# A change to a kernel

A Trainium2 kernel in Tile for eight cores. Each change is traced through the code before it is run; then its result is given, and at the end why.

## The inputs

From the reference program:

~~~python
D_MODEL = 1024
BATCH = 1
SEQ = 512
DEPTH = 1
CHUNK = 64
N_META = 16
META_PAD = CHUNK - N_META
Q_BLOCK = 128
FOX_HEADS = 8
FOX_HEAD_DIM = 64
FOX_WIDTH = FOX_HEADS * FOX_HEAD_DIM
GDN_HEADS = 8
GDN_HEAD_DIM = 64
GDN_WIDTH = GDN_HEADS * GDN_HEAD_DIM
GDN_CONV = 4
D_FF = 2816
FFN_CONV = 3
IN_SPLITS = (3 * FOX_WIDTH, FOX_HEADS, 3 * GDN_WIDTH, GDN_WIDTH, GDN_HEADS, GDN_HEADS, 2 * D_MODEL)
IN_WIDTH = 3 * FOX_WIDTH + FOX_HEADS + 4 * GDN_WIDTH + 2 * GDN_HEADS + 2 * D_MODEL
RMS_EPS = 1e-6
NEG_INF = -1e30
kernel_name = "hybrid_fox_gdn_convffn_meta"
_first_inputs = setup_float32
_narrow_inputs = setup_float32
~~~

The reference program's inputs, by name, type and shape, before any split over the cores:

~~~text
x: bfloat16 [1, 512, 1024]
meta_tokens: bfloat16 [16, 1024]
w_in: bfloat16 [1, 1024, 5656]
fgt_bias: bfloat16 [1, 8]
gdn_conv_w: bfloat16 [1, 4, 1536]
gdn_a_log: bfloat16 [1, 8]
gdn_dt_bias: bfloat16 [1, 8]
gdn_norm_w: bfloat16 [1, 64]
gate_bias: bfloat16 [1, 2048]
w_branch_fox: bfloat16 [1, 512, 1024]
w_branch_gdn: bfloat16 [1, 512, 1024]
w_out: bfloat16 [1, 1024, 1024]
norm_mix_w: bfloat16 [1, 1024]
norm_ffn_w: bfloat16 [1, 1024]
ffn_w_up: bfloat16 [1, 1024, 5632]
ffn_conv_w: bfloat16 [1, 3, 5632]
ffn_conv_b: bfloat16 [1, 5632]
ffn_w_down: bfloat16 [1, 2816, 1024]
norm_final_w: bfloat16 [1024]
~~~

## The kernel

This version passes the check below.

~~~python
import numpy as np
import ml_dtypes
from concourse import mybir
import concourse.bass as bass
BF = mybir.dt.bfloat16
F = mybir.dt.float32
AF = mybir.ActivationFunctionType
OP = mybir.AluOpType
GROUPS = [list(range(8))]
EPS = 1e-6
NEG = -1e30
P = 106
NB = 5
T = P * NB
HALF = [(0, 3), (3, 2)]
KA = 6
LEVELS = (2, 4, 8, 16, 32, 64)
def input_shard_spec():
    return {}
def _consts():
    i = np.arange(128)
    p, f = i[:, None], i[None, :]
    ident = (p == f).astype(np.float32)
    blocks = [np.where(f > p, NEG, 0.0),
              np.where(f < p, NEG, 0.0),
              -(((p % 2 == 0) & (f == p + 1)).astype(np.float32))]
    for b in LEVELS:
        m = (((p // b) % 2 == 1) & (f // b == p // b - 1)).astype(np.float32)
        blocks.append(-m.T)
    eye = np.zeros((128, 448))
    eye[0:32, 96:128] = np.eye(32)
    eye[32:64, 320:352] = np.eye(32)
    blocks.append(eye)
    cb = np.concatenate(blocks, 1).astype(ml_dtypes.bfloat16)
    triu = (p <= f).astype(np.float32)
    stril = (p > f).astype(np.float32)
    quad = (p % 32 == f % 32).astype(np.float32)
    cf = np.concatenate([triu, stril, quad], 1).astype(ml_dtypes.bfloat16)
    return ident.astype(ml_dtypes.bfloat16), cb, cf
def kernel(tc, ins, outs, dbg=None):
    nc = tc.nc
    out = outs[0]
    V, S, G, PE, SP = nc.vector, nc.scalar, nc.gpsimd, nc.tensor, nc.sync
    ci_np, cb_np, cf_np = _consts()
    ci_d = nc.inline_tensor(ci_np, name="ci_tab")
    cb_d = nc.inline_tensor(cb_np, name="cb_tab")
    cf_d = nc.inline_tensor(cf_np, name="cf_tab")
    pid = SP.partition_id()
    with tc.sbuf_pool(name="sb", bufs=1) as sb, tc.sbuf_pool(name="wk", bufs=2) as wk, \
            tc.psum_pool(name="pp", bufs=6) as pp, tc.psum_pool(name="pq", bufs=1) as pq:
        def ps(shape, dt=F, name="ps"):
            return pp.tile(shape, dt, tag="ps", name=name)
        def mm(o, l, r, start=True, stop=True):
            PE.matmul(o, l, r, start=start, stop=stop, skip_group_check=True)
        x = ins["x"][0]
        meta = ins["meta_tokens"]
        w_in = ins["w_in"][0]
        identb_t = sb.tile([128, 128], BF, name="identb")
        cb = sb.tile([128, cb_np.shape[1]], BF, name="cb")
        cfb = sb.tile([128, 384], BF, name="cfb")
        identf_t = sb.tile([128, 128], F, name="identf")
        cf = sb.tile([128, 384], F, name="cf")
        S.dma_start(out=identb_t[:], in_=ci_d[:, :])
        junkA = sb.tile([128, 1024], BF, name="junkA")
        wz = sb.tile([128, 128], BF, name="wz")
        V.memset(wz[:], 0.0)
        xt = [sb.tile([P, 1024], BF, name=f"xt{b}") for b in range(NB)]
        V.memset(xt[4][96:P, :], 0.0)
        SP.dma_start(out=xt[0][0:16], in_=meta[:, :])
        SP.dma_start(out=xt[0][16:P], in_=x[0:90, :])
        for b in range(1, NB):
            n = min(P, 528 - b * P)
            SP.dma_start(out=xt[b][0:n], in_=x[b * P - 16:b * P - 16 + n, :])
        prowm = sb.tile([8, 128], BF, name="prowm")
        S.dma_start(out=prowm[:], in_=ins["norm_mix_w"][0].rearrange("(k p) -> k p", p=128))
        prow = sb.tile([32, 192], BF, name="prow")
        V.memset(prow[:], 0.0)
        def wload(name, cols):
            n = sum(c[1] for c in cols)
            t = sb.tile([128, 8, n], BF, name=name)
            o = 0
            for off, c in cols:
                SP.dma_start(out=t[:, :, o:o + c], in_=w_in[:, bass.ds(off, c)].rearrange("(k p) c -> p k c", p=128))
                o += c
            return t
        w_gqk = wload("w_gqk", [(pid * 64 + 1544, 64), (pid * 64 + 1544 + 512, 64)])
        w_nat = wload("w_nat", [(pid + 3592, 1), (pid + 3600, 1), (pid + 1536, 1), (pid * 64 + 3080, 64), (pid * 64 + 1024, 64)])
        hs = sb.tile([128, 4], BF, name="hs")
        V.memset(hs[:], 0.0)
        SP.dma_start(out=prow[0:4, :].rearrange("t (i c) -> t i c", i=3), in_=ins["gdn_conv_w"][0].rearrange("t (i c) -> t i c", i=3)[:, :, bass.ds(pid * 64, 64)])
        w_vq = wload("w_vq", [(pid * 64 + 1544 + 1024, 64), (pid * 64, 64)])
        SP.dma_start(out=hs[:, 2:3], in_=ins["gdn_dt_bias"][:, bass.ds(pid, 1)].partition_broadcast(128))
        SP.dma_start(out=hs[:, 3:4], in_=ins["gdn_a_log"][:, bass.ds(pid, 1)].partition_broadcast(128))
        SP.dma_start(out=hs[:, 0:1], in_=ins["fgt_bias"][:, bass.ds(pid, 1)].partition_broadcast(128))
        SP.dma_start(out=cfb[:], in_=cf_d[:, :])
        SP.dma_start(out=cb[:], in_=cb_d[:, :])
        w_fk = wload("w_fk", [(pid * 64 + 512, 64)])
        nw = sb.tile([128, 64], BF, name="nw")
        SP.dma_start(out=nw[:], in_=ins["gdn_norm_w"][0:1, :].partition_broadcast(128))
        xown = sb.tile([66, 1024], BF, name="xown")
        for hf in range(2):
            SP.dma_start(out=xown[hf * 32:hf * 32 + 32], in_=x[bass.ds(pid * 32 + hf * 256, 32), :])
        SP.dma_start(out=xown[64:66], in_=meta[14:16, :])
        SP.dma_start(out=prow[8:16, 0:128], in_=ins["norm_ffn_w"][0].rearrange("(k p) -> k p", p=128))
        SP.dma_start(out=prow[16:32, 0:128], in_=ins["gate_bias"][0].rearrange("(k p) -> k p", p=128))
        w_gate = [[sb.tile([128, 4, 1024], BF, name=f"w_gate{i}{kh}", tag=f"big{2 * i + kh}") for kh in range(2)] for i in range(2)]
        for i in range(2):
            for k in range(0, 8, 2):
                SP.dma_start(out=w_gate[i][k // 4][:, k % 4:k % 4 + 2], in_=w_in[k * 128:(k + 2) * 128, 3608 + 1024 * i:4632 + 1024 * i].rearrange("(k p) c -> p k c", p=128))
        w_br = []
        for nm in ("w_branch_fox", "w_branch_gdn"):
            t = sb.tile([128, 4, 1024], BF, name=nm)
            SP.dma_start(out=t[:], in_=ins[nm][0].rearrange("(p e) c -> p e c", e=4))
            w_br.append(t)
        w_o = [sb.tile([128, 4, 1024], BF, name=f"w_o{kh}") for kh in range(2)]
        for k in range(0, 8, 2):
            SP.dma_start(out=w_o[k // 4][:, k % 4:k % 4 + 2], in_=ins["w_out"][0][k * 128:(k + 2) * 128].rearrange("(k p) c -> p k c", p=128))
        w_up = [sb.tile([128, 8, 352], BF, name=f"w_up{g}") for g in range(2)]
        for g in range(2):
            for k in range(0, 8, 4):
                SP.dma_start(out=w_up[g][:, k:k + 4], in_=ins["ffn_w_up"][0][k * 128:(k + 4) * 128, bass.ds(pid * 352 + g * 2816, 352)].rearrange("(k p) c -> p k c", p=128))
        KR = [128, 128, 96]
        prow2 = sb.tile([24, 128], BF, name="prow2")
        V.memset(prow2[:], 0.0)
        fw, fb = ins["ffn_conv_w"][0], ins["ffn_conv_b"]
        for g in range(2):
            for k in range(3):
                r0 = g * 12 + k * 4
                SP.dma_start(out=prow2[r0:r0 + 3, 0:KR[k]], in_=fw[:, bass.ds(pid * 352 + g * 2816 + k * 128, KR[k])])
                SP.dma_start(out=prow2[r0 + 3:r0 + 4, 0:KR[k]], in_=fb[:, bass.ds(pid * 352 + g * 2816 + k * 128, KR[k])])
        w_dn = sb.tile([128, 3, 1024], BF, name="w_dn")
        SP.dma_start(out=w_dn[:, 0:2], in_=ins["ffn_w_down"][0][bass.ds(pid * 352, 256), :].rearrange("(k p) c -> p k c", p=128))
        SP.dma_start(out=w_dn[0:96, 2], in_=ins["ffn_w_down"][0][bass.ds(pid * 352 + 256, 96), :])
        wfb = sb.tile([128, 256], BF, name="wfb")
        nf = ins["norm_final_w"].rearrange("(c n) -> c n", c=4)
        for q in range(4):
            SP.dma_start(out=wfb[q * 32:(q + 1) * 32], in_=nf[q:q + 1, :].partition_broadcast(32))
        identb = identb_t[:]
        foxm = cb[:, 0:128]
        maskT = cb[:, 128:256]
        m1T = cb[:, 256:384]
        mT = [cb[:, 384 + 128 * i:512 + 128 * i] for i in range(6)]
        esel = cb[0:64, 1152:1600]
        V.tensor_copy(identf_t[:], identb)
        identf = identf_t[:]
        triu = cf[:, 0:128]
        stril = cf[:, 128:256]
        quadm = cf[:, 256:384]
        onesf = sb.tile([128, 128], F, name="onesf")
        V.memset(onesf[:], 1.0)
        onesb = sb.tile([128, 1], BF, name="onesb")
        V.memset(onesb[:], 1.0)
        nhalf = sb.tile([128, 8], F, name="nhalf")
        V.memset(nhalf[:], -0.5)
        phalf = sb.tile([128, 8], F, name="phalf")
        V.memset(phalf[:], 0.5)
        cst = sb.tile([128, 4], F, name="cst")
        V.memset(cst[:, 1:2], 1.0)
        junkV = sb.tile([128, 1024], BF, name="junkV")
        hTa = [sb.tile([128, KA, n * P], BF, name=f"hTa{h}") for h, (b0, n) in enumerate(HALF)]
        hTb = [sb.tile([128, 8 - KA, n * P], BF, name=f"hTb{h}") for h, (b0, n) in enumerate(HALF)]
        def hTk(h, k):
            return hTa[h][:, k] if k < KA else hTb[h][:, k - KA]
        ss = [sb.tile([P, n], F, name=f"ss{h}") for h, (b0, n) in enumerate(HALF)]
        rstd = [sb.tile([P, n], F, name=f"rstd{h}") for h, (b0, n) in enumerate(HALF)]
        rbc = [sb.tile([128, n * P], F, name=f"rbc{h}") for h, (b0, n) in enumerate(HALF)]
        mixw_t = sb.tile([128, 8], F, name="mixw")
        mixw = mixw_t[:]
        def mixload():
            ptm = ps([128, 8], BF, "ptm")
            PE.transpose(ptm[:], prowm[:], identb[0:8, 0:8])
            V.tensor_copy(mixw_t[:], ptm[:])
        def blk(h, j):
            b = HALF[h][0] + j
            p = ps([128, KA, P], BF, "xT")
            p2 = ps([128, 8 - KA, P], BF, "xT2")
            for k in range(8):
                PE.transpose(p[:, k] if k < KA else p2[:, k - KA], xt[b][:, k * 128:(k + 1) * 128], identb[0:P, 0:P])
            V.tensor_tensor(hTa[h][:, :, j * P:(j + 1) * P], p[:, 0:KA], mixw[:, 0:KA].unsqueeze(2).to_broadcast([128, KA, P]), OP.mult)
            for k in range(KA, 8):
                S.activation(hTb[h][:, k - KA, j * P:(j + 1) * P], p2[:, k - KA], AF.Copy, scale=mixw[:, k:k + 1])
        def sqs(h, j):
            b = HALF[h][0] + j
            acc = ss[h][:, j:j + 1]
            if b % 2 == 0:
                S.activation(junkA[0:P, :], xt[b][:], AF.Square, accum_out=acc)
            else:
                V.tensor_tensor_reduce(junkV[0:P, :], xt[b][:], xt[b][:], 1.0, 0.0, OP.mult, OP.add, acc)
        def stat(h):
            n = HALF[h][1]
            V.tensor_scalar(ss[h][:], ss[h][:], 1.0 / 1024, EPS, OP.mult, OP.add)
            G.tensor_tensor(rstd[h][:], ss[h][:], nhalf[0:P, 0:n], OP.pow)
        def rbcs(h):
            n = HALF[h][1]
            pr = ps([128, n * P], F, "pr")
            for j in range(n):
                mm(pr[:, j * P:(j + 1) * P], rstd[h][:, j:j + 1].to_broadcast([P, 128]), identf[0:P, 0:P])
            S.copy(rbc[h][:], pr[:])
        def proj(w, h, M, lo=0):
            n = HALF[h][1] * P
            p = ps([128, n], F, "proj")
            for k in range(8):
                mm(p[lo:lo + M], w[:, k, :], hTk(h, k), start=k == 0, stop=k == 7)
            return p
        uqk = [sb.tile([128, 3 + n * P], BF, name=f"uqk{h}") for h, (b0, n) in enumerate(HALF)]
        uvq = [sb.tile([128, 3 + n * P], BF, name=f"uvq{h}") for h, (b0, n) in enumerate(HALF)]
        V.memset(uqk[0][:, 0:3], 0.0)
        V.memset(uvq[0][:, 0:3], 0.0)
        def evac(u, h, p):
            n = HALF[h][1] * P
            V.tensor_tensor(u[h][:, 3:3 + n], p[:], rbc[h][:], OP.mult)
            if h == 0:
                V.tensor_copy(u[1][:, 0:3], u[0][:, 3 * P:3 * P + 3])
        nall = sb.tile([P, NB, 131], F, name="nall")
        znat = nall[:, :, 3:67]
        vnat = sb.tile([P, NB, 64], BF, name="vnat")
        fba = nall
        def nat(h):
            b0, n = HALF[h]
            for j in range(n):
                b = b0 + j
                p = ps([P, 131], F, "nat")
                for k in range(8):
                    mm(p[:], hTk(h, k)[:, j * P:(j + 1) * P], w_nat[:, k, :], start=k == 0, stop=k == 7)
                V.tensor_scalar(nall[:, b], p[:], rstd[h][:, j:j + 1], None, OP.mult)
        hsf = sb.tile([128, 4], F, name="hsf")
        y = sb.tile([P, NB, 2], F, name="y")
        e1 = sb.tile([P, NB, 2], F, name="e1")
        A_ = sb.tile([128, 1], F, name="A_")
        beta = sb.tile([P, NB], F, name="beta")
        sp = sb.tile([P, NB, 2], F, name="sp")
        g = sb.tile([P, NB], F, name="g")
        spf = sb.tile([P, NB], F, name="spf")
        def soft():
            V.tensor_scalar(y[:, :, 0], fba[:, :, 2], hsf[0:P, 0:1], -1.0, OP.add, OP.mult)
            V.tensor_scalar(y[:, :, 1], fba[:, :, 1], hsf[0:P, 2:3], None, OP.add)
            S.activation(e1[:], y[:], AF.Abs)
            S.activation(e1[:], e1[:], AF.Exp, scale=-1.0)
            S.activation(A_[:], hsf[:, 3:4], AF.Exp)
            S.activation(beta[:], fba[:, :, 0], AF.Tanh, scale=0.5)
            S.activation(e1[:], e1[:], AF.Ln, bias=cst[0:P, 1:2])
        def soft1():
            V.scalar_tensor_tensor(sp[:], y[:], 0.0, e1[:], OP.max, OP.add)
            V.tensor_scalar(g[:], sp[:, :, 1], A_[0:P], -1.0, OP.mult, OP.mult)
            for h, (b0, n) in enumerate(HALF):
                V.tensor_tensor(gl_[h][:], stril[0:P, 0:P].unsqueeze(1).to_broadcast([P, n, P]),
                                g[:, b0:b0 + n].unsqueeze(2).to_broadcast([P, n, P]), OP.mult)
            G.tensor_scalar(beta[:], beta[:], 0.5, 0.5, OP.mult, OP.add)
            G.tensor_copy(spf[:], sp[:, :, 0])
        pgs = []
        def decay_mm():
            pg = ps([P, 2, NB], F, "pg")
            mm(pg[:, 0], triu[0:P, 0:P], g[:])
            mm(pg[:, 1], onesf[0:P, 0:P], g[:])
            pgs.append(pg)
        ge = sb.tile([P, 3, NB], F, name="ge")
        e = sb.tile([P, 3, NB], F, name="e")
        def decay():
            pg = pgs[0]
            V.tensor_copy(ge[:, 0], pg[:, 0])
            V.tensor_copy(ge[:, 2], pg[:, 1])
            V.tensor_tensor(ge[:, 1], ge[:, 2], ge[:, 0], OP.subtract)
            S.activation(e[:], ge[:], AF.Exp)
        DT = [sb.tile([P, n, P], F, name=f"DT{h}") for h, (b0, n) in enumerate(HALF)]
        gl_ = [sb.tile([P, n, P], F, name=f"gl{h}") for h, (b0, n) in enumerate(HALF)]
        def dts(h):
            b0, n = HALF[h]
            W = ps([P, n, P], F, "W")
            mm(W[:], identb[0:P, 0:P], maskT[0:P, 0:P].unsqueeze(1).to_broadcast([P, n, P]), True, False)
            for i in range(n):
                mm(W[:, i], gl_[h][:, i], triu[0:P, 0:P], False, i == n - 1)
            return lambda: S.activation(DT[h][:], W[:], AF.Exp)
        par = sb.tile([128, 8], F, name="par")
        cdq = [sb.tile([128, 128], BF, name=f"cdq{j}") for j in range(4)]
        cdv = [sb.tile([64, 64], BF, name=f"cdv{j}") for j in range(4)]
        def cwts():
            pt = ps([128, 2, 4], BF, "pt")
            PE.transpose(pt[:, 0], prow[0:4, 0:128], identb[0:4, 0:4])
            PE.transpose(pt[0:64, 1], prow[0:4, 128:192], identb[0:4, 0:4])
            V.tensor_copy(par[:, 0:4], pt[:, 0])
            V.tensor_copy(par[0:64, 4:8], pt[0:64, 1])
            for j in range(4):
                V.tensor_scalar(cdq[j][:], identb, par[:, j:j + 1], None, OP.mult)
            for j in range(4):
                S.activation(cdv[j][:], identb[0:64, 0:64], AF.Copy, scale=par[0:64, 4 + j:5 + j])
        kvT = [sb.tile([128, n * P], BF, name=f"kvT{h}") for h, (b0, n) in enumerate(HALF)]
        qT = [sb.tile([64, n * P], BF, name=f"qT{h}") for h, (b0, n) in enumerate(HALF)]
        sqk = [sb.tile([64, n * P], BF, name=f"sqk{h}") for h, (b0, n) in enumerate(HALF)]
        sqq = [sb.tile([64, n * P], BF, name=f"sqq{h}") for h, (b0, n) in enumerate(HALF)]
        def conv(h, kv):
            n = HALF[h][1] * P
            if kv:
                p = ps([128, n], F, "conv")
                for j in range(4):
                    mm(p[0:64], cdq[j][:, 64:128], uqk[h][:, j:j + n], j == 0, j == 3)
                for j in range(4):
                    mm(p[64:128], cdv[j][:], uvq[h][0:64, j:j + n], j == 0, j == 3)
                d, M = kvT[h], 128
            else:
                p = ps([64, n], F, "convq")
                for j in range(4):
                    mm(p[:], cdq[j][:, 0:64], uqk[h][:, j:j + n], j == 0, j == 3)
                d, M = qT[h], 64
            th = wk.tile([128, 3 * P], F, name="th")
            def fin_():
                S.activation(th[0:M, 0:n], p[:], AF.Tanh, scale=0.5)
                V.scalar_tensor_tensor(d[:], th[0:M, 0:n], 1.0, p[:], OP.add, OP.mult)
                if kv:
                    V.tensor_tensor(sqk[h][:], d[0:64], d[0:64], OP.mult)
                else:
                    S.activation(sqq[h][:], d[0:64], AF.Square)
            return fin_
        zs = sb.tile([P, NB, 64], F, name="zs")
        nwf = sb.tile([128, 64], F, name="nwf")
        dd = [dict(), dict()]
        def gdn(h):
            b0, n = HALF[h]
            r = dd[h]
            def t_(shape, dt, name):
                return sb.tile(shape, dt, name=f"{name}_{h}")
            def ck(t, i):
                return t[:, i * P:(i + 1) * P]
            def bcm(m):
                return m[0:P, 0:P].unsqueeze(1).to_broadcast([P, n, P])
            css = ps([P, 2, 4], F, "css")
            for i in range(n):
                mm(css[:, 0, i:i + 1], ck(sqk[h], i), onesb[0:64, :])
            KK = ps([P, n, P], F, "KK")
            for i in range(n):
                kk = ck(kvT[h], i)[0:64]
                mm(KK[:, i], kk, kk)
            c = t_([P, n], F, "c")
            kn = t_([P, n], F, "kn")
            V.tensor_scalar(kn[:], css[:, 0, 0:n], 4e-6, None, OP.add)
            V.reciprocal(c[:], kn[:])
            V.tensor_tensor(c[:], c[:], beta[:, b0:b0 + n], OP.mult)
            yield
            NT = t_([P, n, P], BF, "NT")
            for i in range(n):
                V.scalar_tensor_tensor(NT[:, i], KK[:, i], c[:, i:i + 1], DT[h][:, i], OP.mult, OP.mult)
            pn = ps([P, n, 128], BF, "pn")
            for i in range(n):
                PE.transpose(pn[:, i], ck(kvT[h], i), identb)
            U = wk.tile([P, n, P], BF, name=f"U{h}")
            V.tensor_tensor(U[:], NT[:], bcm(m1T), OP.mult)
            V.tensor_tensor(U[:], U[:], bcm(identb), OP.add)
            NmT = []
            for li in range(6):
                t = t_([P, n, P], BF, f"NmT{li}")
                (V if li < 2 else G).tensor_tensor(t[:], NT[:], bcm(mT[li]), OP.mult)
                NmT.append(t)
            G.tensor_tensor(kn[:], kn[:], phalf[0:P, 0:n], OP.pow)
            yield
            pT0 = ps([P, n, P], BF, "pT0")
            for i in range(n):
                PE.transpose(pT0[:, i], U[:, i], identb[0:P, 0:P])
            Tt = wk.tile([P, n, P], BF, name=f"T{h}")
            S.copy(Tt[:], pT0[:])
            yield
            kvn = t_([P, n, 128], BF, "kvn")
            S.copy(kvn[:], pn[:])
            for li in range(6):
                pX = ps([P, n, P], F, "pX")
                for i in range(n):
                    mm(pX[:, i], NmT[li][:, i], Tt[:, i])
                X = wk.tile([P, n, P], BF, name=f"X{h}")
                if h == 0:
                    V.tensor_copy(X[:], pX[:])
                else:
                    S.copy(X[:], pX[:])
                yield
                last = li == 5
                pU = ps([P, n, P], F, "pU")
                for i in range(n):
                    mm(pU[:, i], X[:, i], U[:, i])
                if not last:
                    pT = ps([P, n, P], F, "pT")
                    mm(pT[:], identb[0:P, 0:P], Tt[:], True, False)
                    for i in range(n):
                        mm(pT[:, i], U[:, i], X[:, i], False, i == n - 1)
                    Tt = wk.tile([P, n, P], BF, name=f"T{h}")
                    S.copy(Tt[:], pT[:])
                Un = wk.tile([P, n, P], BF, name=f"U{h}")
                V.tensor_tensor(Un[:], pU[:], U[:], OP.add)
                U = Un
                if li == 0:
                    rhs = t_([P, n, 128], BF, "rhs")
                    kt = t_([P, n, 64], BF, "kt")
                    ce = t_([P, 3, n], F, "ce")
                    V.tensor_scalar(ce[:, 0], kn[:], 0.5, None, OP.mult)
                    V.tensor_scalar(ce[:, 1], e[:, 0, b0:b0 + n], -1.0, None, OP.mult)
                    V.tensor_tensor(ce[:, 2], c[:], e[:, 1, b0:b0 + n], OP.mult)
                    def bce(i):
                        return ce[:, i].unsqueeze(2).to_broadcast([P, n, 64])
                    G.tensor_tensor(rhs[:, :, 0:64], kvn[:, :, 64:128], bce(0), OP.mult)
                    G.tensor_tensor(rhs[:, :, 64:128], kvn[:, :, 0:64], bce(1), OP.mult)
                    G.tensor_tensor(kt[:], kvn[:, :, 0:64], bce(2), OP.mult)
                if li == 3:
                    KQ = ps([P, n, P], F, "KQ")
                    for i in range(n):
                        mm(KQ[:, i], ck(kvT[h], i)[0:64], ck(qT[h], i))
                    AT = t_([P, n, P], BF, "AT")
                    for i in range(n):
                        V.scalar_tensor_tensor(AT[:, i], KQ[:, i], c[:, i:i + 1], DT[h][:, i], OP.mult, OP.mult)
                if li == 4:
                    css = ps([P, 4], F, "cssq")
                    for i in range(n):
                        mm(css[:, i:i + 1], ck(sqq[h], i), onesb[0:64, :])
                    qe = t_([P, n], F, "qe")
                    V.tensor_scalar(qe[:], css[:, 0:n], 64e-6, 64 * 4e-12, OP.mult, OP.add)
                if last:
                    r["U"] = U
                yield
            pv = ps([P, n, 128], F, "pv")
            for i in range(n):
                mm(pv[:, i], U[:, i], rhs[:, i])
            vk = t_([P, n, 128], BF, "vk")
            if h == 0:
                V.tensor_copy(vk[:], pv[:])
            else:
                S.copy(vk[:], pv[:])
            yield
            pM = ps([64, n, 64], F, "pM")
            for i in range(n):
                mm(pM[:, i], vk[:, i, 64:128], kt[:, i], True, False)
                mm(pM[:, i], cdI[:, b0 + i], identb[0:64, 0:64], False, True)
            pB = ps([64, n, 64], F, "pB")
            for i in range(n):
                mm(pB[:, i], kt[:, i], vk[:, i, 0:64])
            MT = t_([64, n, 64], BF, "MT")
            S.copy(MT[:], pM[:])
            Bs = t_([64, n, 64], F, "Bs")
            V.tensor_copy(Bs[:], pB[:])
            r.update(AT=AT, qe=qe, Bs=Bs, MT=MT, vk=vk)
            yield
        qd = [sb.tile([64, n, P], F, name=f"qd{h}", tag=f"gl{h}") for h, (b0, n) in enumerate(HALF)]
        cdI = sb.tile([64, NB, 64], BF, name="cdI")
        def qdec(h):
            b0, n = HALF[h]
            p = ps([64, n, P], F, "Vp")
            for i in range(n):
                mm(p[:, i], g[:, b0 + i:b0 + i + 1].to_broadcast([P, 64]), triu[0:P, 0:P])
            S.activation(qd[h][:], p[:], AF.Exp)
        def qdec2(h):
            n = HALF[h][1]
            V.tensor_tensor(qd[h][:], qd[h][:], qT[h][:].rearrange("p (n t) -> p n t", n=n), OP.mult)
        def qmat(h):
            b0, n = HALF[h]
            r = dd[h]
            pQ = ps([64, n, P], F, "pQ")
            for i in range(n):
                mm(pQ[:, i], r["vk"][:, i, 64:128], r["AT"][:, i])
            QM = sb.tile([64, n, P], BF, name=f"QM_{h}")
            V.tensor_tensor(QM[:], pQ[:], qd[h][:], OP.add)
            r["QM"] = QM
        onf = sb.tile([P, NB, 64], BF, name="onf")
        fk = sb.tile([128, T], BF, name="fk")
        nc8 = sb.tile([P, T], F, name="nc8")
        def slots(dst, src):
            pot = ps([64, T], BF, "pot")
            for b in range(NB):
                PE.transpose(pot[:, b * P:(b + 1) * P], src[:, b], identb[0:P, 0:P])
            V.tensor_copy(dst[:, :, 0:64].rearrange("p s (h t) -> p h s t", h=2), pot[:, 16:528].rearrange("p (h s t) -> p h s t", h=2, s=8))
            V.tensor_copy(dst[:, :, 64:66], pot[:, 14:16].unsqueeze(1).to_broadcast([64, 8, 2]))
        def a2a(i):
            inc = ca.remote_dma_broadcast_einops(orc[i][:], osl[i][:], remote_sem=ca.sems[i], rearrange="R (d e) S f -> S (R d) e f", sizes={"e": 4})
            ca.wait_inc(ca.sems[i], inc, acquire=[orc[i][:]])
        osl = [sb.tile([64, 8, 66], BF, name=f"osl{i}") for i in range(2)]
        orc = [sb.tile([128, 4, 66], BF, name=f"orc{i}") for i in range(2)]
        pre = sb.tile([P, NB], F, name="pre")
        def fkp(h):
            b0, n = HALF[h]
            p = proj(w_fk, h, 64, 64)
            V.tensor_tensor(fk[64:128, b0 * P:(b0 + n) * P], p[64:128], rbc[h][64:128], OP.mult)
        def prefix():
            G.memset(pre[:, 0:1], 0.0)
            for b in range(4):
                G.tensor_tensor(pre[:, b + 1:b + 2], pre[:, b:b + 1], spf[:, b:b + 1], OP.add)
        def csum(h):
            b0, n = HALF[h]
            pc = ps([P, n, P], F, "pc")
            for i in range(n):
                mm(pc[:, i], spf[:, b0 + i:b0 + i + 1].to_broadcast([P, P]), triu[0:P, 0:P], True, False)
                mm(pc[:, i], pre[:, b0 + i:b0 + i + 1].to_broadcast([P, P]), onesf[0:P, 0:P], False, True)
            S.activation(nc8[:, b0 * P:(b0 + n) * P], pc[:].rearrange("p n t -> p (n t)"), AF.Copy, scale=8.0)
        def foxb(b):
            h = 0 if b < 3 else 1
            j = b - HALF[h][0]
            nk = (b + 1) * P
            lq = uvq[h][64:128, 3 + j * P:3 + (j + 1) * P]
            pieces = [(0, nk)] if nk <= 512 else [(0, 4 * P), (4 * P, P)]
            s2 = wk.tile([P, T], F, name="s2")
            mx = wk.tile([P, 2], F, name="mx")
            for pi, (k0, w) in enumerate(pieces):
                sp_ = pq.tile([128, 512], F, name="S_", tag="S_") if pi == 0 else ps([128, 512], F, "S_2")
                dg = k0 + w == nk
                mm(sp_[0:P, 0:w], lq, fk[64:128, k0:k0 + w], True, not dg)
                if dg:
                    mm(sp_[0:P, w - P:w], identb[0:P, 0:P], foxm[0:P, 0:P], False, True)
                V.tensor_tensor_reduce(s2[:, k0:k0 + w], sp_[0:P, 0:w], nc8[:, k0:k0 + w], 0.125, -3e38, OP.add, OP.max, mx[:, pi:pi + 1])
            if len(pieces) > 1:
                V.tensor_tensor(mx[:, 0:1], mx[:, 0:1], mx[:, 1:2], OP.max)
            V.tensor_scalar(mx[:, 0:1], mx[:, 0:1], -1.0, None, OP.mult)
            yield
            pb = wk.tile([P, T], BF, name="pb")
            lsum = wk.tile([P, 1], F, name="lsum")
            S.activation(pb[:, 0:nk], s2[:, 0:nk], AF.Exp, bias=mx[:, 0:1], accum_out=lsum[:])
            yield
            V.reciprocal(lsum[:], lsum[:])
            pP = ps([P, NB, P], BF, "pP")
            for jj in range(b + 1):
                PE.transpose(pP[:, jj], pb[:, jj * P:(jj + 1) * P], identb[0:P, 0:P])
            PT = wk.tile([P, NB, P], BF, name="PT")
            S.copy(PT[:, 0:b + 1], pP[:, 0:b + 1])
            yield
            pO = ps([P, 64], F, "pO")
            for jj in range(b + 1):
                mm(pO[:], PT[:, jj], vnat[:, jj], jj == 0, jj == b)
            S.activation(onf[:, b], pO[:], AF.Copy, scale=lsum[:])
            yield
        def foxy():
            for q in range(2):
                py = ps([128, 4, 66], F, "pyf")
                for k in range(4):
                    for ee in range(4):
                        mm(py[:, k], w_br[0][:, ee, (q * 4 + k) * 128:(q * 4 + k + 1) * 128], orc[0][:, ee], ee == 0, ee == 3)
                V.scalar_tensor_tensor(mf[q][:], gth[0][:, q * 4:q * 4 + 4], 1.0, py[:], OP.add, OP.mult)
                yield
        mf = [sb.tile([128, 4, 66], BF, name=f"mf{q}") for q in range(2)]
        gth = [sb.tile([128, 8, 66], F, name=f"gth{gi}") for gi in range(2)]
        parl = sb.tile([128, 32], F, name="parl")
        ffnw = parl[:, 8:16]
        gb = sb.tile([128, 16], F, name="gb")
        hTo = sb.tile([128, 8, 66], BF, name="hTo")
        xT = sb.tile([128, 8, 66], BF, name="xT")
        def gates_pre():
            so_ = sb.tile([66, 1], F, name="sown")
            S.activation(junkA[0:66, :], xown[:], AF.Square, accum_out=so_[:])
            V.tensor_scalar(so_[:], so_[:], 1.0 / 1024, EPS, OP.mult, OP.add)
            G.tensor_tensor(so_[:], so_[:], nhalf[0:66, 0:1], OP.pow)
            V.tensor_scalar(nwf[:], nw[:], 0.5, None, OP.mult)
            zt = sb.tile([P, NB, 64], F, name="zt", tag="junkV")
            S.activation(zt[:], znat, AF.Tanh, scale=0.5)
            V.scalar_tensor_tensor(zs[:], zt[:], 1.0, znat, OP.add, OP.mult)
            G.tensor_tensor(zs[:], zs[:], nwf[0:P].unsqueeze(1).to_broadcast([P, NB, 64]), OP.mult)
            yield
            pxT = ps([128, 8, 66], BF, "pxT")
            for k in range(8):
                PE.transpose(pxT[:, k], xown[:, k * 128:(k + 1) * 128], identb[0:66, 0:66])
            S.copy(xT[:], pxT[:])
            ptl = ps([128, 32], BF, "ptl")
            PE.transpose(ptl[:], prow[:, 0:128], identb[0:32, 0:32])
            V.tensor_copy(parl[:], ptl[:])
            xnf = sb.tile([66, 1024], F, name="xnf")
            V.tensor_scalar(xnf[:], xown[:], so_[:], None, OP.mult)
            V.tensor_scalar(gb[:], parl[:, 16:32], 0.5, None, OP.mult)
            yield
            for q in range(2):
                p = ps([128, 4, 66], F, "xoT")
                for k in range(4):
                    PE.transpose(p[:, k], xnf[:, (q * 4 + k) * 128:(q * 4 + k + 1) * 128], identf[0:66, 0:66])
                V.tensor_tensor(hTo[:, q * 4:q * 4 + 4], p[:], mixw[:, q * 4:q * 4 + 4].unsqueeze(2).to_broadcast([128, 4, 66]), OP.mult)
                yield
        def gates():
            for q in range(4):
                p = ps([128, 4, 66], F, "pgt")
                for k4 in range(4):
                    cc_ = q * 4 + k4
                    for k in range(8):
                        mm(p[:, k4], w_gate[cc_ // 8][k // 4][:, k % 4, (cc_ % 8) * 128:(cc_ % 8 + 1) * 128], hTo[:, k], k == 0, k == 7)
                    if k4 % 2 == 1:
                        yield
                for k4 in range(4):
                    cc_ = q * 4 + k4
                    S.activation(gth[cc_ // 8][:, cc_ % 8], p[:, k4], AF.Tanh, scale=0.5, bias=gb[:, cc_:cc_ + 1])
                yield
        def chain(*gs):
            for g_ in gs:
                yield from g_
        ga = gdn(0)
        gb_ = gdn(1)
        gt = gates()
        fy = foxy()
        gp = gates_pre()
        l1 = chain(foxb(0), foxb(2), foxb(4))
        l2 = chain(foxb(1), foxb(3))
        done = set()
        def step(s):
            if id(s) in done:
                return
            try:
                next(s)
            except StopIteration:
                done.add(id(s))
        ET = mybir.EngineType
        with tc.collective(replica_groups=GROUPS, shared_outs=[orc[0][:], orc[1][:]], sems=2) as ca, \
                tc.manual_schedule(engines={ET.PE, ET.Activation, ET.DVE, ET.Pool}):
            pw_ = pq.tile([128, 512], F, name="pw_", tag="pw_")
            def warm(c):
                for i in range(c):
                    mm(pw_[:].rearrange("p (a b) -> p a b", a=4), wz[:], wz[:].unsqueeze(1).to_broadcast([128, 4, 128]), True, True)
            warm(7)
            mixload()
            blk(0, 0)
            sqs(0, 0)
            sqs(0, 1)
            blk(0, 1)
            warm(1)
            blk(0, 2)
            sqs(0, 2)
            warm(1)
            blk(1, 0)
            blk(1, 1)
            stat(0)
            sqs(1, 0)
            sqs(1, 1)
            stat(1)
            G.tensor_copy(cf[:], cfb[:])
            G.tensor_copy(hsf[:], hs[:])
            pa0 = proj(w_gqk, 0, 128)
            rbcs(0)
            pa1 = proj(w_gqk, 1, 128)
            evac(uqk, 0, pa0)
            rbcs(1)
            cwts()
            nat(0)
            evac(uqk, 1, pa1)
            nat(1)
            soft()
            pa0 = proj(w_vq, 0, 128)
            evac(uvq, 0, pa0)
            pa1 = proj(w_vq, 1, 128)
            evac(uvq, 1, pa1)
            f0 = conv(0, True)
            f1 = conv(1, True)
            soft1()
            prefix()
            d0 = dts(0)
            f0()
            d1 = dts(1)
            f1()
            warm(1)
            step(ga)
            step(gb_)
            d0()
            f2 = conv(0, False)
            step(ga)
            d1()
            step(gb_)
            f2()
            f3 = conv(1, False)
            decay_mm()
            f3()
            decay()
            fkp(0)
            V.tensor_copy(vnat[:], nall[:, :, 67:131])
            step(ga)
            step(gb_)
            fkp(1)
            step(gp)
            rnd = 0
            for b in range(NB):
                G.tensor_scalar(cdI[:, b], identb[0:64, 0:64], e[0:64, 2, b:b + 1], None, OP.mult)
            sent = []
            def fox_send():
                if id(l1) in done and id(l2) in done and not sent:
                    sent.append(1)
                    slots(osl[0], onf)
                    a2a(0)
            while "U" not in dd[0] or "U" not in dd[1]:
                step(ga)
                step(gb_)
                if rnd == 0:
                    csum(0)
                    csum(1)
                step(gp)
                if rnd >= 2:
                    step(l1)
                if rnd >= 3:
                    step(l2)
                    if "U" not in dd[1]:
                        step(gt)
                rnd += 1
            step(ga)
            step(gb_)
            step(l1)
            step(l2)
            qdec(0)
            step(gt)
            step(ga)
            step(gb_)
            step(gt)
            S0 = sb.tile([64, NB, 64], BF, name="Sst")
            og = sb.tile([P, NB, 64], BF, name="og")
            V.tensor_copy(S0[:, 1], dd[0]["Bs"][:, 0])
            def scan(i):
                r = dd[0 if i < 3 else 1]
                ii = i if i < 3 else i - 3
                pS = ps([64, 64], F, "pS")
                mm(pS[:], r["MT"][:, ii], S0[:, i])
                V.tensor_tensor(S0[:, i + 1], pS[:], r["Bs"][:, ii], OP.add)
            def outp(h):
                b0, n = HALF[h]
                r = dd[h]
                po = ps([P, n, 64], F, "po")
                for i in range(n):
                    b = b0 + i
                    mm(po[:, i], r["AT"][:, i], r["vk"][:, i, 0:64], True, b == 0)
                    if b:
                        mm(po[:, i], r["QM"][:, i], S0[:, b], False, True)
                yield
                o2 = sb.tile([P, n, 64], F, name=f"o2{h}", tag=f"DT{h}")
                S.activation(o2[:], po[:], AF.Square)
                o_ = sb.tile([P, n, 64], F, name=f"o_{h}", tag=f"rbc{h}")
                V.tensor_tensor(o_[:], po[:], zs[:, b0:b0 + n], OP.mult)
                so = sb.tile([P, n], F, name=f"so{h}")
                V.reduce_sum(so[:], o2[:], axis=mybir.AxisListType.X)
                V.scalar_tensor_tensor(so[:], so[:], 1.0 / 64, r["qe"][:], OP.mult, OP.add)
                G.tensor_tensor(so[:], so[:], nhalf[0:P, 0:n], OP.pow)
                yield
                V.tensor_tensor(og[:, b0:b0 + n], o_[:], so[:].unsqueeze(2).to_broadcast([P, n, 64]), OP.mult)
                yield
            oA, oB = outp(0), outp(1)
            pws = [ps([128, 4, 66], F, f"pw{q}") for q in range(2)]
            for q in range(2):
                mm(pws[q][:], wz[:], wz[:, 0:66].unsqueeze(1).to_broadcast([128, 4, 66]), True, False)
            def wout(src, kq, q, stop=False):
                for j in range(4):
                    for k in range(4):
                        mm(pws[q][:, j], w_o[kq][:, k, (q * 4 + j) * 128:(q * 4 + j + 1) * 128], src[kq][:, k], False, stop and j == 3 and k == 3)
            scan(1)
            while id(l1) not in done or id(l2) not in done:
                step(l1)
                step(l2)
            scan(2)
            qdec2(0)
            qdec(1)
            scan(3)
            fox_send()
            qmat(0)
            step(gt)
            qdec2(1)
            qmat(1)
            step(oA)
            step(oA)
            step(oB)
            step(oB)
            step(fy)
            step(oA)
            step(fy)
            wout(mf, 0, 0)
            step(oB)
            slots(osl[1], og)
            for _ in range(60):
                step(gt)
            wout(mf, 0, 1)
            wout(mf, 1, 0)
            wout(mf, 1, 1)
            a2a(1)
        h2f = [sb.tile([128, 8, 258], BF, name=f"h2f{hf}", tag=f"big{hf}") for hf in range(2)]
        rec = [sb.tile([128, 8, 256], BF, name=f"rec{hf}", tag=f"big{2 + hf}") for hf in range(2)]
        ev = [sb.tile([128, 8, 256], BF, name="ev0", tag="w_branch_fox")] + [sb.tile([64, 8, 256], BF, name=f"ev{1 + i}", tag=("w_branch_gdn", "hTa0")[i]) for i in range(2)]
        with tc.collective(replica_groups=GROUPS, shared_outs=[t[:] for t in h2f + rec + ev], sems=7) as cc, \
                tc.manual_schedule(engines={ET.PE, ET.Activation, ET.DVE, ET.Pool}):
            h1 = sb.tile([128, 8, 66], F, name="h1", tag="xnf")
            h1h = sb.tile([128, 8, 66], BF, name="h1h", tag="xt0")
            h1l = sb.tile([128, 8, 66], BF, name="h1l", tag="xt1")
            mg = [sb.tile([128, 4, 66], BF, name=f"mg{q}") for q in range(2)]
            for q in range(2):
                py = ps([128, 4, 66], F, "pyg")
                for k in range(4):
                    for ee in range(4):
                        mm(py[:, k], w_br[1][:, ee, (q * 4 + k) * 128:(q * 4 + k + 1) * 128], orc[1][:, ee], ee == 0, ee == 3)
                V.scalar_tensor_tensor(mg[q][:], gth[1][:, q * 4:q * 4 + 4], 1.0, py[:], OP.add, OP.mult)
            for kq in range(2):
                for q in range(2):
                    wout(mg, kq, q, kq == 1)
            sq = sb.tile([128, 8, 66], BF, name="sq", tag="xt4")
            pr1 = ps([66, 1], F, "pr1")
            for q in range(2):
                qs_ = slice(q * 4, q * 4 + 4)
                V.scalar_tensor_tensor(h1[:, qs_], pws[q][:], 0.5, xT[:, qs_], OP.mult, OP.add)
                S.activation(sq[:, qs_], h1[:, qs_], AF.Square, scale=1.0 / 32)
                for k in range(q * 4, q * 4 + 4):
                    mm(pr1[:], sq[:, k], onesb[:], k == 0, k == 7)
            r1 = sb.tile([66, 1], F, name="r1")
            V.tensor_scalar(r1[:], pr1[:], EPS, None, OP.add)
            r2 = sb.tile([66, 1], F, name="r2")
            G.tensor_tensor(r2[:], r1[:], nhalf[0:66, 0:1], OP.pow)
            hw_ = sb.tile([128, 8, 66], F, name="hw_", tag="junkV")
            V.tensor_tensor(hw_[:], h1[:], ffnw.unsqueeze(2).to_broadcast([128, 8, 66]), OP.mult)
            S.copy(h1h[:], h1[:])
            warm(2)
            prr = ps([128, 66], F, "prr")
            mm(prr[:], r2[:].to_broadcast([66, 128]), identf[0:66, 0:66])
            h2s = [sb.tile([128, 8, 32], BF, name=f"h2s{hf}") for hf in range(2)]
            for hf in range(2):
                ts = slice(hf * 32, hf * 32 + 32)
                V.tensor_tensor(h2s[hf][:], hw_[:, :, ts], prr[:, ts].unsqueeze(1).to_broadcast([128, 8, 32]), OP.mult)
                inc = cc.remote_dma_broadcast_einops(h2f[hf][:, :, 2:258], h2s[hf][:], remote_sem=cc.sems[hf], repeat="R p k f -> S p k (R f)")
                if hf == 0:
                    V.tensor_tensor(h2f[0][:, :, 0:2], hw_[:, :, 64:66], prr[:, 64:66].unsqueeze(1).to_broadcast([128, 8, 2]), OP.mult)
                cc.wait_inc(cc.sems[hf], inc, acquire=[h2f[hf][:]])
            V.tensor_tensor(h1l[:], h1[:], h1h[:], OP.subtract)
            pt2 = ps([128, 32], BF, "pt2")
            PE.transpose(pt2[:, 0:24], prow2[:], identb[0:24, 0:24])
            par2 = sb.tile([128, 24], F, name="par2")
            S.copy(par2[:], pt2[:, 0:24])
            tot = pq.tile([128, 2, 256], F, name="tot", tag="S_")
            mm(tot[:].rearrange("p a (b c) -> p (a b) c", b=2), wz[:], wz[:].unsqueeze(1).to_broadcast([128, 4, 128]), True, False)
            for src in (h1h, h1l):
                warm(2)
                for hf in range(2):
                    for k in range(8):
                        q, j = k // 2, k % 2
                        mm(tot[q * 32:q * 32 + 32, hf, j * 128:(j + 1) * 128], src[:, k, hf * 32:hf * 32 + 32], identb, False, False)
            V.tensor_copy(h2f[1][:, :, 0:2], h2f[0][:, :, 256:258])
            actT = [[sb.tile([128, 256], BF, name=f"actT{k}{hf}") for hf in range(2)] for k in range(3)]
            def up(k, hf):
                R_ = KR[k]
                cv = []
                for gi in range(2):
                    p = ps([R_, 258], F, "pu")
                    for kk in range(8):
                        mm(p[:], w_up[gi][:, kk, k * 128:k * 128 + R_], h2f[hf][:, kk], kk == 0, kk == 7)
                    pc0 = gi * 12 + k * 4
                    a0 = wk.tile([128, 256], F, name=f"a0{gi}", tag=("s2", "a01")[gi])
                    S.activation(a0[0:R_], p[:, 2:258], AF.Identity, scale=par2[0:R_, pc0 + 2:pc0 + 3], bias=par2[0:R_, pc0 + 3:pc0 + 4])
                    V.scalar_tensor_tensor(a0[0:R_], p[:, 1:257], par2[0:R_, pc0 + 1:pc0 + 2], a0[0:R_], OP.mult, OP.add)
                    V.scalar_tensor_tensor(a0[0:R_], p[:, 0:256], par2[0:R_, pc0:pc0 + 1], a0[0:R_], OP.mult, OP.add)
                    cv.append(a0)
                th = wk.tile([128, 256], F, name="thf", tag="th")
                S.activation(th[0:R_], cv[0][0:R_], AF.Tanh, scale=0.5)
                V.scalar_tensor_tensor(th[0:R_], th[0:R_], 1.0, cv[0][0:R_], OP.add, OP.mult)
                o4 = actT[k][hf][0:R_].rearrange("p (b r i) -> p r b i", b=2, r=8)
                G.tensor_tensor(o4, th[0:R_].rearrange("p (r b i) -> p r b i", b=2, r=8), cv[1][0:R_].rearrange("p (r b i) -> p r b i", b=2, r=8), OP.mult)
            part = [[sb.tile([128, 2, 2, 256], BF, name=f"part{hf}{ch}", tag=("w_o0", "xt2", "w_o1", "xt3")[2 * hf + ch]) for ch in range(2)] for hf in range(2)]
            def send(hf, ch):
                inc = cc.remote_dma_broadcast_einops(rec[hf][ch * 64:(ch + 1) * 64], part[hf][ch][:].rearrange("p q b c -> p (q b) c"), remote_sem=cc.sems[2 + hf], rearrange="R (S i) j c -> S (j i) R c", sizes={"i": 16})
                if ch == 1:
                    cc.wait_inc(cc.sems[2 + hf], 2 * inc, acquire=[rec[hf][:]])
            def down(hf, mid=None):
                pd = {}
                for ks in ((0, 1), (2,)):
                    for ch in range(2):
                        for b in range(2):
                            if (b, ch) not in pd:
                                pd[b, ch] = ps([128, 512], F, "pd")
                            p = pd[b, ch]
                            for k in ks:
                                mm(p[:], actT[k][hf][0:KR[k], b * 128:(b + 1) * 128], w_dn[0:KR[k], k, ch * 512:(ch + 1) * 512], k == 0, k == 2)
                            if 2 in ks:
                                dst = part[hf][ch][:, :, b]
                                src = p[:].rearrange("p (q c) -> p q c", q=2)
                                if b == 0 or hf == 0:
                                    S.activation(dst, src, AF.Copy, scale=0.5)
                                else:
                                    V.tensor_scalar(dst, src, 0.5, None, OP.mult)
                        if 2 in ks:
                            send(hf, ch)
                    if mid is not None:
                        mid()
                        mid = None
            sf = [sb.tile([128, 1], F, name=f"sf{hf}") for hf in range(2)]
            def total(hf):
                for r in range(8):
                    mm(tot[:, hf], identb, rec[hf][:, r], False, r == 7)
                S.activation(junkA[:, 0:256], tot[:, hf], AF.Square, scale=1.0 / 32, accum_out=sf[hf][:])
            def pows(hf):
                pf2 = ps([128, 1], F, "pf2")
                mm(pf2[:], quadm, sf[hf][:])
                rf = sb.tile([128, 1], F, name=f"rf{hf}")
                V.tensor_scalar(rf[:], pf2[:], EPS, None, OP.add)
                rf2 = sb.tile([128, 1], F, name=f"rf2{hf}")
                G.tensor_tensor(rf2[:], rf[:], nhalf[:, 0:1], OP.pow)
                return rf2
            def final(hf, rf2):
                fin = sb.tile([128, 256], BF, name=f"fin{hf}")
                V.scalar_tensor_tensor(fin[:], tot[:, hf], rf2[:], wfb[:], OP.mult, OP.mult)
                for i in range(1 + hf):
                    n = 128 // (1 + hf)
                    e_ = ev[hf + i]
                    inc = cc.remote_dma_broadcast_einops(e_[:], fin[i * n:(i + 1) * n], remote_sem=cc.sems[4 + hf + i], repeat="R p f -> S p R f")
                    cc.wait_inc(cc.sems[4 + hf + i], inc, acquire=[e_[:]])
                    for q in range(n // 32):
                        o = out[0].rearrange("(h r t) (q c) -> h q t r c", h=2, t=32, q=4)[hf, q + 2 * i]
                        (SP, S)[hf * (q % 2)].dma_start(out=o, in_=e_[q * 32:(q + 1) * 32])
            for k in range(3):
                up(k, 0)
            up(0, 1)
            down(0)
            up(1, 1)
            up(2, 1)
            total(0)
            rfs = []
            down(1, lambda: rfs.append(pows(0)))
            final(0, rfs[0])
            warm(8)
            total(1)
            final(1, pows(1))
        if dbg is not None:
            dbg(locals())
~~~

## The check

Each version is built for the chip and then run in the instruction-level simulator with its race detector on. The run must end, and the outputs must be finite and agree with the reference within bounds. A version can fail by a data race, a semaphore race, a deadlock, NaN or inf, wrong values, a read of memory that it has not written, or a refusal by the build. The simulator fills memory that was never written with NaN and refuses most reads of bytes that still belong to an earlier tile. Tile gives a tile its slot at its first write; tiles of one tag take their slots in the order in which the code first writes them, while other ready work may be reordered; a deadlock over slots is found when the kernel is built.

## Change 1, to the kernel above

~~~diff
--- before.py
+++ after.py
@@ -383,7 +383,7 @@
                 Un = wk.tile([P, n, P], BF, name=f"U{h}")
                 V.tensor_tensor(Un[:], pU[:], U[:], OP.add)
                 U = Un
-                if li == 0:
+                if li == 2:
                     rhs = t_([P, n, 128], BF, "rhs")
                     kt = t_([P, n, 64], BF, "kt")
                     ce = t_([P, 3, n], F, "ce")
@@ -602,15 +602,15 @@
             warm(7)
             mixload()
             blk(0, 0)
-            sqs(0, 0)
-            sqs(0, 1)
             blk(0, 1)
             warm(1)
             blk(0, 2)
-            sqs(0, 2)
             warm(1)
             blk(1, 0)
             blk(1, 1)
+            sqs(0, 0)
+            sqs(0, 1)
+            sqs(0, 2)
             stat(0)
             sqs(1, 0)
             sqs(1, 1)
@@ -618,12 +618,12 @@
             G.tensor_copy(cf[:], cfb[:])
             G.tensor_copy(hsf[:], hs[:])
             pa0 = proj(w_gqk, 0, 128)
+            pa1 = proj(w_gqk, 1, 128)
             rbcs(0)
-            pa1 = proj(w_gqk, 1, 128)
             evac(uqk, 0, pa0)
-            rbcs(1)
             cwts()
             nat(0)
+            rbcs(1)
             evac(uqk, 1, pa1)
             nat(1)
             soft()
@@ -647,20 +647,9 @@
             step(ga)
             d1()
             step(gb_)
-            f2()
-            f3 = conv(1, False)
-            decay_mm()
-            f3()
-            decay()
-            fkp(0)
-            V.tensor_copy(vnat[:], nall[:, :, 67:131])
             step(ga)
             step(gb_)
-            fkp(1)
-            step(gp)
             rnd = 0
-            for b in range(NB):
-                G.tensor_scalar(cdI[:, b], identb[0:64, 0:64], e[0:64, 2, b:b + 1], None, OP.mult)
             sent = []
             def fox_send():
                 if id(l1) in done and id(l2) in done and not sent:
@@ -671,24 +660,37 @@
                 step(ga)
                 step(gb_)
                 if rnd == 0:
+                    f2()
+                    f3 = conv(1, False)
+                    f3()
+                if rnd == 1:
+                    decay_mm()
+                    fkp(0)
+                    decay()
+                    for b in range(NB):
+                        G.tensor_scalar(cdI[:, b], identb[0:64, 0:64], e[0:64, 2, b:b + 1], None, OP.mult)
+                if rnd == 2:
+                    fkp(1)
+                    V.tensor_copy(vnat[:], nall[:, :, 67:131])
                     csum(0)
+                if rnd == 3:
                     csum(1)
-                step(gp)
-                if rnd >= 2:
+                if rnd >= 1:
+                    step(gp)
+                if rnd >= 3:
                     step(l1)
-                if rnd >= 3:
+                if rnd >= 4:
                     step(l2)
-                    if "U" not in dd[1]:
+                    if rnd > 4 and "U" not in dd[1]:
                         step(gt)
                 rnd += 1
             step(ga)
             step(gb_)
             step(l1)
             step(l2)
-            qdec(0)
-            step(gt)
             step(ga)
             step(gb_)
+            qdec(0)
             step(gt)
             S0 = sb.tile([64, NB, 64], BF, name="Sst")
             og = sb.tile([P, NB, 64], BF, name="og")
@@ -790,7 +792,7 @@
             hw_ = sb.tile([128, 8, 66], F, name="hw_", tag="junkV")
             V.tensor_tensor(hw_[:], h1[:], ffnw.unsqueeze(2).to_broadcast([128, 8, 66]), OP.mult)
             S.copy(h1h[:], h1[:])
-            warm(2)
+            warm(4)
             prr = ps([128, 66], F, "prr")
             mm(prr[:], r2[:].to_broadcast([66, 128]), identf[0:66, 0:66])
             h2s = [sb.tile([128, 8, 32], BF, name=f"h2s{hf}") for hf in range(2)]
~~~

### Trace

1. Diff, in order.
 - `if li == 0` becomes `if li == 2`: moves the writes of `rhs`, `kt`, `ce`, which read `kn`, `e`, `c`, `kvn`.
 - `sqs(0, *)` moves behind `blk(1, 1)`: `junkA`, `junkV`, `ss[0]`.
 - The second `proj(w_gqk, ...)` goes before `rbcs(0)`, and `rbcs(1)` behind `nat(0)`: `ps` banks, `rbc`.
 - `f2`, `f3`, `decay_mm`, `decay`, `fkp`, `vnat`, `cdI` move into the loop; `csum(0)` and `csum(1)` move within it, from round 0 to rounds 2 and 3. `gp`, `l1`, `l2` and `gt` start later.
 - One `step(gt)` is dropped, and `qdec(0)` follows the last pair of `ga`/`gb_` steps.
 - `warm(2)` becomes `warm(4)`: `pw_`.

2. Does the later `sqs` break `stat(0)`? The order is now `blk(1, 1)`, `sqs(0, 0)`, `sqs(0, 1)`, `sqs(0, 2)`, `stat(0)`. All three columns of `ss[0]` are written before `V.tensor_scalar(ss[h][:]...)`. `sqs(0, 1)` writes `junkV` well before `zt` takes that tag. Between the transposes, each `blk` evacuates its `xT` and `xT2` before the next. This closes.

3. Does the projection order run out of `ps` slots (six)? Live are `pa0`, `pa1` and `pr`, which makes three. `S.copy(rbc[h][:], pr[:])` frees `pr` and `evac(uqk, 0, pa0)` frees `pa0`. Then `cwts` uses one bank and each `nat` tile one, with `pa1` held. `rbcs(1)` writes `rbc[1]` before `evac(uqk, 1, pa1)` reads it. `rstd[1]` comes from `stat(1)`, earlier. The peak is well under six.

4. Could `f2`, now called late, leave PE waiting for a bank? `W0`, `W1`, `KK0`, `KK1` are live after the first `ga` and `gb_` steps. `d0()` frees `W0`, and `f2 = conv(0, False)` takes `convq`: four live. Step 2 of `ga` frees `KK0` through `NT`, then takes `pn0`. `d1()` frees `W1`, and step 2 of `gb_` frees `KK1` and takes `pn1`. Held: `convq`, `pn0`, `pn1`. Step 3 of each adds one `pT0` and copies it out.
 Round 0 is step 4: `S.copy(kvn[:], pn[:])` frees `pn`, and `pX` comes and goes. Then `f2()` reads `convq`. No bank's reader lies behind a write that needs that bank. The `th` tag (two slots) sees f0, f1, f2, f3 in order, each finished in its own `fin_`.

5. gdn steps against loop rounds. Round r runs step r+4: round 1 is the second half of li=0 (step 5), round 5 that of li=2 (step 9), round 7 that of li=3 (step 11), round 9 that of li=4 (step 13), round 11 that of li=5 (step 15), where `r["U"]` is set for both halves. So the loop has 12 rounds.

6. Is `e` written before the moved block reads it? `decay()` runs in round 1, after the steps of that round. `V.tensor_scalar(ce[:, 1], e[:, 0, ...])` now runs in round 5. With the old `li == 0` it would have run in round 1 ahead of `decay()`; the move to 2 closes exactly that. `kn` received its pow in step 2 and `kvn` its copy in step 4. `rhs` is first read by `mm(pv[:, i], U[:, i], rhs[:, i])` in step 16, and `kt` in step 17.

7. The other moved producers.
 - `qT[0]` and `qT[1]` are written in round 0; `KQ` reads them in round 7. `sqq` is read in round 9.
 - `cdI` is written by G in round 1 after `decay()`; `pM` reads it in step 17, after the loop. Its operands are SBUF, which suits GpSimd: the Trainium skill's PSUM page bars it only from PSUM.
 - In round 1 `pg` stays live across `fkp(0)`; two banks suffice.

8. Does FoX attention start before its inputs exist? `fkp(0)` is in round 1, `fkp(1)` and `csum(0)` in round 2, `csum(1)` in round 3 ahead of `step(l1)`. `l1` begins in round 3 with `foxb(0)`, which reads `fk[64:128, 0:106]` and `nc8[:, 0:106]`. `l2` begins in round 4 with `foxb(1)`. `foxb(3)` first reads `csum(1)`'s half on the fifth `l2` step, round 8. `vnat` is written in round 2 and first read by `pO` on the fourth `l1` step, round 6.
 The lag between `l1` and `l2` remains one round, so the two-slot tags `s2`, `pb`, `PT` see 0, 1, 2, 3, 4 again. The single `S_` bank is read within each step.

9. Does `gt` start before `hTo` is whole? `gp` runs in rounds 1, 2, 3, 4: statistics, transposes and `xnf`, `hTo[:, 0:4]`, `hTo[:, 4:8]`. `gt` needs `rnd > 4`, so round 5 is its first. `gb` is written in round 2. Closed by that guard.

10. Does the later `gt` reach `gth[0]` in time for `foxy`? Rounds 5 to 10 give six steps; in round 11 `"U"` is already in `dd[1]`. Three steps finish each group of four, so the sixth completes `gth[0]`. One more step follows the loop and one more precedes `fy`. `V.scalar_tensor_tensor(mf[q][:], gth[0]...)` therefore reads written data. The `range(60)` loop runs the rest of the twelve, completing `gth[1]` before the second collective.

11. Slots at the tail. After the loop step 7 holds a `pgt`, and `pws` takes two more: three live. Remaining are three for `pS`, `pP`, `pO`, `pQ`, `po`, `pyf`, `pot`. `oA`'s `po` is consumed by its second step before `oB`'s is written. `Vp` in `qdec` is consumed at once. Step 9 in the `range(60)` loop frees `pgt` before the next takes a bank. No cycle.

12. `l1` has ten steps by the end of the straight code; the `while` after `scan(1)` gives the last two and the stop. `l2` ends on its ninth. Hence `fox_send()` after `scan(3)` finds both done and sends exactly once, as `foxy` needs for `orc[0]`.

13. `qdec(0)` writes `qd[0]`, tag `gl0`. The last reader of `gl_[0]` is `dts(0)`, long before; `qdec2(0)` and `qmat(0)` follow. `r.update` still happens at step 17, before `dd[0]["Bs"]` is read. `warm(4)` adds two matmuls into `pw_`, which nothing reads and which has its own tag. No tile grows.

14. Weighing: all moved reads keep a producer earlier in the code, and the most banks held across steps stay below six. The riskiest access is `ce` reading `e`, closed by `if li == 2` (round 5) against `decay()` in round 1; next is `gt` on `hTo`, closed by `rnd > 4`. No fault was found, so the forecast is a pass.

Verdict before the run: it passes the check (chance of passing: 92 in 100).

### Result

The version passed the check.

## Why change 1 passed

A near version read memory that it had not written, or went out of bounds:

~~~text
concourse.bass_interp.WorkerFailure: Worker process crashed during simulation: 1 (exit code 1), 2 (exit code 1), 3 (exit code 1), 4 (exit code 1), 5 (exit code 1), 6 (exit code 1), 7 (exit code 1), 8 (exit code 1)
Worker 1 raised RuntimeError: Attempt to read data for sbuf tensor hTo_294 (id: 113) accessed memory that's uninitialized
(The other workers' errors are in this exception's `raised`, and on stderr.)
~~~

From that version to this one:

~~~diff
--- before.py
+++ after.py
@@ -676,5 +676,5 @@
                 if rnd == 3:
                     csum(1)
-                if rnd >= 2:
+                if rnd >= 1:
                     step(gp)
                 if rnd >= 3:
@@ -682,5 +682,5 @@
                 if rnd >= 4:
                     step(l2)
-                    if "U" not in dd[1]:
+                    if rnd > 4 and "U" not in dd[1]:
                         step(gt)
                 rnd += 1
~~~

The place most easily broken is `hTo`, which `gates_pre` fills in its third and fourth steps (`hTo[:, q * 4:q * 4 + 4]`) and which each matmul step of `gates`, the first two of every three, reads whole (`hTo[:, k]` for eight values of `k`). The rule comes from the code and the message: each half must be written, in the order of the code, before the first `step(gt)`.

The near version started `gp` at `rnd >= 2`, so its four steps fell in rounds 2, 3, 4 and 5. `gt` started in round 4, after only the third `gp` step. Its first matmul group needed `hTo[:, 4:8]`, written in round 5. The message names that tensor: `hTo_294` "accessed memory that's uninitialized".

This version runs `gp` in rounds 1 to 4 and `gt` from round 5. By the printed order either edit alone would suffice, because `step(gp)` stands before `step(gt)` within a round: the early start puts the fourth step in round 4, the later `gt` puts both in round 5. Each edit alone was not run.

The other moved read holds too: `ce` takes `e` in round 5 under `li == 2`, while `decay()` writes it in round 1.

On a chip. No chip run of this version is shown, and a pass in the simulator leaves that open.

The trace in hindsight. The forecast was right. Step 9 decided it: `gp` in rounds 1 to 4, `gt` from round 5. It credits only "Closed by that guard"; with `gp` in rounds 1 to 4 the guard is spare, since round 4 would already see both halves. Steps 5 to 12 recount correctly: 12 rounds, `ce` in round 5, six `gt` steps before the loop ends, ten `l1` and nine `l2` steps after the pair that follows it. The pass shows, for the build and the simulator, that the slots do not deadlock; the bank counts of steps 3, 4 and 11 themselves were argued from live tiles and not from a full slot trace.

To carry over. When generators stepped by a round counter are delayed, tabulate which round runs each producer step and each first consumer step, and compare them over the whole range the consumer reads, including the order of the calls within one round.
